# A change to a kernel

A Trainium2 kernel in raw Bass. Each change is traced through the code before it is run; then its result is given, and at the end why.

## The inputs

From the reference program:

~~~python
D_MODEL = 1024
BATCH = 1
SEQ = 1024
DEPTH = 1
EXPAND = 2
D_INNER = EXPAND * D_MODEL
D_CONV = D_INNER // 2
D_RET = D_INNER - D_CONV
RET_HEADS = 4
RET_QK_DIM = 256
RET_V_DIM = D_RET // RET_HEADS
CONV_WIDTH = 31
CHUNK = 128
ROPE_BASE = 10000.0
NORM_EPS = 1e-6
N_IN = 3 * D_CONV + 2 * RET_HEADS * RET_QK_DIM + 2 * D_RET
_first_inputs = first_inputs
_narrow_inputs = first_inputs
CHUNK_2 = 64
D_MIX = D_MODEL
HEAD_DIM = 64
GROUP_W = D_MIX // 4
A_GROUPS = GROUP_W // HEAD_DIM
A_BLOCK = 128
B_HEADS = GROUP_W // HEAD_DIM
B_PREV_CHUNKS = 8
B_BAND = (B_PREV_CHUNKS + 1) * CHUNK_2
REL_CLIP = 128
C_HEADS = GROUP_W // HEAD_DIM
IDX_HEADS = 8
IDX_DIM = 64
TOPK_MAX = 256
Q_BLOCK = 128
T5_BUCKETS = 32
T5_MAX_DIST = 128
N_MEM = 256
M_HEADS = GROUP_W // HEAD_DIM
DEEPNORM_ALPHA = (2 * DEPTH) ** 0.25
DEEPNORM_BETA = (8 * DEPTH) ** -0.25
LN_EPS = 1e-5
D_IN = sum(SPLITS)
_first_inputs_2 = second_inputs
_narrow_inputs_2 = second_inputs
CHUNK_3 = 64
D_FF = 2816
def setup_inputs(seed=0):
    out = dict(first_inputs(seed))
    for name, value in second_inputs(seed + 1).items():
        if name != "x":
            out[name + "_2"] = value
    for name, value in third_inputs(seed + 2).items():
        if name != "x":
            out[name + "_3"] = value
    return out
def setup_inputs(seed=0):
    import zlib
    import numpy as np
    out = dict(_drawn_inputs(seed))
    spreads = {}
    factors = {}
    for name, (base, spread) in spreads.items():
        noise = np.random.default_rng([zlib.crc32(name.encode()), seed]).standard_normal(out[name].shape)
        drawn = base * np.exp(spread * noise) if base else spread * noise
        out[name] = __import__('jax').numpy.asarray(drawn.astype(out[name].dtype))
    for name, factor in factors.items():
        out[name] = (out[name] * factor).astype(out[name].dtype)
    return out
~~~

## The kernel

This version passes the check below. Parts that the changes do not touch are left out, as marked.

~~~python
from contextlib import ExitStack
import numpy as np
import concourse.bass as bass
from concourse import mybir
F32 = mybir.dt.float32
F32R = mybir.dt.float32r
I32 = mybir.dt.int32
ACT = mybir.ActivationFunctionType
ALU = mybir.AluOpType
AXX = mybir.AxisListType.X
P = 128
S = 1024
D = 1024
KT = D // P
TT = S // P
# ... lines 16 to 18 left out
HEADS = 4
# ... lines 20 to 38 left out
T2 = {"a_u": (0, 2), "a_g": (2, 2), "bq": (4, 2), "bk": (6, 2), "bg": (8, 2), "cq": (10, 2), "ck": (12, 2),
# ... lines 40 to 44 left out
        self.eng, self.sem, self.n = eng, sem, 0
# ... lines 46 to 54 left out
def bcast(ap, offset, n, reps=P):
    return bass.AP(ap.tensor, offset, [[0, reps], [1, n]])
def build(nc, a, out):
    top = ExitStack()
    held = []
    def sem(name):
        held.append(nc.alloc_semaphore(name))
        return held[-1]
# ... lines 63 to 66 left out
    def at(kb, name, shape, dt=F32):
        size = 4 * int(np.prod(shape[1:]))
        assert kb * 1024 + size <= 206 * 1024, (name, kb, size)
        return nc.alloc_sbuf_tensor_at(name, shape, dt, offset=17 * 1024 + int(kb * 1024))
    with top:
# ... lines 72 to 74 left out
        ones_row = at(3.5, "ones_row", [1, P])
# ... lines 76 to 79 left out
        pair = [top.enter_context(nc.psum_tensor(f"pair{i}", [P, 2, HALF], F32)) for i in range(4)]
# ... lines 81 to 83 left out
        def flat(pr):
            return pr[:, :, :].rearrange("p a b -> p (a b)")
# ... lines 86 to 115 left out
        with nc.Block() as block:
            @block.sync
            def _(sp):
                sp.dma_start(cols[:], a["cols"]).then_inc(consts_in, 16)
                sp.dma_start(ident[:], a["ident"]).then_inc(consts_in, 16)
                sp.dma_start(adab[:], bcast(a["ada_b"], 0, 3 * D)).then_inc(consts_in, 16)
# ... lines 122 to 127 left out
            def _(act):
# ... lines 129 to 141 left out
                for k in range(KT):
# ... lines 143 to 145 left out
                    nc.scalar.activation(u_raw[:, k % 2, :], flat(pair[(3 + k) % 4]), ACT.Identity,
                                         bias=msum[:, k:k + 1], scale=g1[:, k:k + 1]).then_inc(xt_free, 1)
            @block.vector
            def _(dve):
                chain = Count(dve, dve1)
                nc.vector.memset(mean_w[:], 1.0 / D)
                nc.vector.memset(ones_row[:], 1.0)
# ... lines 153 to 166 left out
                nc.vector.tensor_tensor(mod[:, 0:D], flat(pair[0]), adab[:, 0:D], ALU.add)
                nc.vector.tensor_tensor(mod[:, D:2 * D], flat(pair[1]), adab[:, D:2 * D], ALU.add)
                chain.then(nc.vector.tensor_tensor(gate_bc[:], flat(pair[2]), adab[:, 2 * D:3 * D], ALU.add))
                for i in range(16):
                    chain.mark(nc.vector.tensor_tensor_reduce(
                        out=mod[:, i * P:(i + 1) * P], in0=mod[:, i * P:(i + 1) * P],
                        in1=ident[:], scale=1.0, scalar=0.0, op0=ALU.mult, op1=ALU.add,
                        accum_out=msum[:, i:i + 1]))
                chain.settle()
                nc.vector.scalar_tensor_tensor(g1[:], msum[:, 8:16], 1.0, col("norm_g"), ALU.add,
# ... lines 177 to 224 left out
        def split_tiles(pool, parts, n, ready, hi_ok, split, used, base):
            w_hi, w_lo = parts
            with pool.Fori(0, n // 2) as i:
                for s in range(2):
                    pool.wait_ge(ready[s], i * 16 + (base // 2 + 1) * 16)
                    pool.wait_ge(used, i * 2 + (base + s + 1))
                    nc.gpsimd.tensor_tensor(w_hi[:, s, :, :], wt[:, s, :, :],
                                            ones_col[:].rearrange("p (a b) -> p a b", b=1).broadcast_to([P, KT, P]),
# ... lines 233 to 357 left out
        def first_scalar(act):
# ... lines 359 to 373 left out
            for n in range(N_JOBS):
                if n < GLU:
                    act.wait_ge(job_mm, n + 1)
                    if n % 2 == 0:
# ... lines 378 to 380 left out
                        nc.scalar.activation(sig[:], flat(pair_of(n)), ACT.Sigmoid).then_inc(sig_ok, 1)
                elif n < V0:
# ... lines 383 to 388 left out
                    nc.scalar.activation(qk_st[:, 2 * (i % 2) + s, :], flat(pair_of(n)), ACT.Copy,
# ... lines 390 to 397 left out
                else:
# ... lines 399 to 404 left out
                    nc.scalar.activation(qk_st[:, m % 2, :], flat(pair_of(n)), ACT.Silu).then_inc(evac, 1)
# ... lines 406 to 414 left out
                if n == G0 + 9:
                    act.wait_ge(sq_mm, 1)
                    nc.scalar.activation(inv[:], flat(pair[3]), ACT.Sqrt, bias=eps6[:]).then_inc(std_ok, 1)
# ... lines 418 to 422 left out
        def first_vector(dve):
# ... lines 424 to 426 left out
            def whole_taps(count):
                for i, j in taps[at_tap[0]:at_tap[0] + count]:
# ... lines 429 to 433 left out
                    if j == 0:
                        nc.vector.tensor_scalar(conv_acc[:], x, w, cols[:, bcol + i:bcol + i + 1], ALU.mult,
                                                ALU.add).then_inc(conv_step, 1)
                        continue
                    dst = conv_acc[:] if j < CONV_W - 1 else aT[:, i, PAD:]
                    nc.vector.scalar_tensor_tensor(dst, x, w, conv_acc[:], ALU.mult, ALU.add).then_inc(conv_step, 1)
                at_tap[0] = min(at_tap[0] + count, len(taps))
            def channel_sum():
                dve.wait_ge(conv_step, len(taps))
                for k in range(1, KT):
                    if k > 1:
                        dve.wait_ge(csum_ok, k - 1)
                    nc.vector.tensor_tensor(csum[:], cT[:, 0, :] if k == 1 else csum[:], cT[:, k, :],
                                            ALU.add).then_inc(csum_ok, 1)
            def center():
                dve.wait_ge(mu_mm, 1)
                for k in range(KT):
                    nc.vector.tensor_tensor(cT[:, k, :], cT[:, k, :], flat(pair[2]), ALU.subtract).then_inc(cent_ok, 1)
            def square_sum():
                for k in range(1, KT):
# ... lines 454 to 456 left out
                    nc.vector.tensor_tensor(sqsum[:], sq[0] if k == 1 else sqsum[:], sq[k % 3],
                                            ALU.add).then_inc(sqsum_ok, 1)
# ... lines 459 to 465 left out
            def rotate(i):
# ... lines 467 to 479 left out
                nc.vector.tensor_tensor(x2, x2, rot1[:], ALU.add).then_inc(rot_step, 1)
# ... lines 481 to 488 left out
            for n in range(N_JOBS):
                if n + 2 < N_JOBS:
                    low_part(n + 2)
                if n < GLU and n % 2:
# ... lines 493 to 495 left out
                    nc.vector.tensor_tensor(aT[:, i, PAD:], flat(pair_of(n)), sig[:], ALU.mult).then_inc(evac, 1)
# ... lines 497 to 703 left out
        def ret_vector(dve):
# ... lines 705 to 718 left out
            for c in range(TT):
# ... lines 720 to 729 left out
                if c < TT - 1:
                    for h in range(HEADS):
                        dve.wait_ge(st_mm, HEADS * c + h + 1)
                        st = state[:, h, :, :].rearrange("p d n -> p (d n)")
                        nc.vector.scalar_tensor_tensor(st, st, float(gamma[h] ** P), st_bank[(HEADS * c + h) % 3],
                                                       ALU.mult, ALU.add).then_inc(st_ok, 1)
# ... lines 736 to 754 left out
            for j in range(KT):
# ... lines 756 to 759 left out
                nc.vector.tensor_tensor(ycT[:, j, :], flat(pw_pair[j % 2]), cgate[:, j % 2, :],
# ... lines 761 to 769 left out
        def project_out(tag, lhs, w_tile, w_order, w_loads, res_src, xt, tmp, small, g_bc, b_bc, g_src, b_src, dst,
# ... lines 771 to 851 left out
            def evacuate(act, t):
                act.wait_ge(tr_mm, t + 1)
                nc.scalar.activation((hT[0] if parts else hT)[:, :, t * P:(t + 1) * P],
                                     flat(pair[2]).rearrange("p (k s) -> p k s", s=P), ACT.Copy).then_inc(tr_ok, 1)
            def run_scalar(act, ahead=None):
                for i, (to, src) in enumerate(vecs):
                    act.dma_start(to[:], bcast(src, 0, D)).then_inc(vec_in, 16)
# ... lines 859 to 881 left out
            def run_vector(dve):
# ... lines 883 to 892 left out
                def low_part(t):
                    dve.wait_ge(tr_ok, t + 1)
                    nc.vector.tensor_tensor(hT[1][:, :, t * P:(t + 1) * P],
                                            flat(pair[2]).rearrange("p (k s) -> p k s", s=P),
                                            hT[0][:, :, t * P:(t + 1) * P].bitcast(F32),
                                            ALU.subtract).then_inc(lo_ok, 1)
                for t in range(TT):
                    x_ = xt[:, t % ring, :]
                    y_ = flat(pair[t % 2])
                    dve.wait_ge(out_mm, t + 1)
                    dve.wait_ge(res_in[t % ring], 16 * (t // ring + 1))
                    if first_norm:
# ... lines 905 to 907 left out
                        nc.vector.tensor_tensor(x_, x_, tmp[:], ALU.add).then_inc(res_ok, 1)
# ... lines 909 to 911 left out
                    else:
                        nc.vector.scalar_tensor_tensor(x_, x_, alpha, y_, ALU.mult, ALU.add).then_inc(res_ok, 1)
                        dve.wait_ge(res_ok, t + 1)
                        if bias:
                            chain.then(nc.vector.tensor_tensor(x_, x_, bias[0][:], ALU.add))
# ... lines 917 to 924 left out
                    nc.vector.scalar_tensor_tensor(x_, x_, rv, b_bc[:], ALU.mult, ALU.add).then_inc(h_ok, 1)
# ... lines 926 to 944 left out
        ch_hi, ch_lo, ch_mm, ch_out, h2_lo_ok = (sem(x) for x in ("ch_hi", "ch_lo", "ch_mm", "ch_out", "h2_lo_ok"))
# ... lines 946 to 976 left out
        def out_sync(sp):
# ... lines 978 to 992 left out
            for to, src in ((lg_bc, a["ln_in_g"]), (lb_bc, a["ln_in_b"]), (fg_bc, a["final_g"])):
                sp.dma_start(to[:], bcast(src, 0, D)).then_inc(vec_in, 16)
# ... lines 995 to 1012 left out
            sp.dma_start(b_row[:], bcast(a["b_row2"], 0, N_R2)).then_inc(b_in, 16)
# ... lines 1014 to 1065 left out
        def out_scalar(act):
# ... lines 1067 to 1082 left out
            def evacuate(t):
                act.wait_ge(tr_mm, t + 1)
                nc.scalar.activation(h2_parts[0][:, :, t * P:(t + 1) * P], flat(pair[1]).rearrange("p (k s) -> p k s", s=P),
# ... lines 1086 to 1114 left out
        def out_vector(dve):
            def add(j, t):
# ... lines 1117 to 1120 left out
                nc.vector.tensor_tensor(tmp1[:], flat(bank_of[j]), gate_bc[:], ALU.mult).then_inc(gate_ok, 1)
                dve.wait_ge(gate_ok, t + 1)
                nc.vector.tensor_tensor(xo[j][:], xo[j][:], tmp1[:], ALU.add).then_inc(res_ok, 1)
# ... lines 1124 to 1135 left out
            def finish(j, t):
                dve.wait_ge(cent_ok2, t + 1)
                nc.vector.scalar_tensor_tensor(xo[j][:], xo[j][:], rv1[:, j:j + 1], lb_bc[:], ALU.mult,
                                               ALU.add).then_inc(h_ok, 1)
            def low_part(t):
                dve.wait_ge(tr_ok, t + 1)
                nc.vector.tensor_tensor(h2_parts[1][:, :, t * P:(t + 1) * P],
                                        flat(pair[1]).rearrange("p (k s) -> p k s", s=P),
# ... lines 1144 to 1148 left out
            for g, tokens in enumerate(O_GROUPS):
                at0 = NK * (g + 1)
                if g:
                    for j, t in enumerate(O_GROUPS[g - 1]):
                        out_lows(dve, NK * g + 12 + j)
                        low_part(t)
                out_lows(dve, at0 + 1)
                add(0, tokens[0])
                out_lows(dve, at0 + 2)
                for j, t in enumerate(tokens[1:]):
                    add(j + 1, t)
                out_lows(dve, at0 + 3)
                dve.wait_ge(rms_ok, g + 1)
                nc.vector.reciprocal(rr1, sd1).then_inc(rr_ok, 1)
                dve.wait_ge(rr_ok, g + 1)
                if g == 0:
                    dve.wait_ge(vec_in, 48)
                for j, t in enumerate(tokens):
                    normalize(j, t)
                    out_lows(dve, at0 + 4 + j)
                for j, t in enumerate(tokens):
                    center(j, t)
                    if j == 1:
                        out_lows(dve, at0 + 7)
                dve.wait_ge(sd_ok, g + 1)
                nc.vector.reciprocal(rv1, sd2).then_inc(rv_ok, 1)
                dve.wait_ge(rv_ok, g + 1)
                for j, t in enumerate(tokens):
                    finish(j, t)
                    out_lows(dve, at0 + 8 + j)
            for t in O_GROUPS[-1]:
                low_part(t)
        row2 = at(148, "row2", [P, TT, N_R2])
        kmT = at(172.25, "kmT", [P, 2, MEM])
        vm = at(174.25, "vm", [P, 2, MEM])
        b_row = at(16, "b_row", [P, N_R2])
        tie = at(16, "tie", [P, S])
        counted = at(13, "counted", [P, 2, S], mybir.dt.uint8)
        iws = at(205, "iws", [P, TT, 8])
        small3 = at(205.25, "small3", [P, 80])
        top_i = at(15.5, "top_i", [P, 3, 6], I32)
        top_f = at(15.625, "top_f", [P, 2, 6])
        def chan(name, i=0):
            return T2[name][0] + i
        def chan_at(o):
            if chan("iq") <= o < chan("mq"):
                return 84 + 4 * (o - chan("iq"))
            return 100 if o == chan("ik") else 20 + 4 * (o - chan("mq")) if o >= chan("mq") else 84 + 4 * o
        chT = [at(chan_at(o), f"ch{o}", [P, S]) for o in range(25)]
        relu = at(104, "relu", [P, 2, S])
        mem_sb = at(84, "mem_sb", [P, 2, D])
        memT = at(92, "memT", [P, KT, MEM])
        w_km = at(100, "w_km", [P, 2, D])
        w_vm = at(108, "w_vm", [P, KT, MEM])
        NR0 = 384
        def row_buffers(n):
            width = N_R2 - NR0 if n else NR0
            return (at(116 + KT * width / 256, f"row_hi{n}", [P, KT, width], F32R),
                    at(116, f"row_raw{n}", [P, KT, width]), at(116, f"row_lo{n}", [P, KT, width], F32R))
        w_row = [row_buffers(n) for n in range(2)]
        SC_AT = {t: sum((u + 1) * P for u in range(2, t)) for t in range(2, TT)}
        choice = at(184.5, "choice", [P, sum((u + 1) * P for u in range(2, TT))])
        ch_raw = [wt[:, 0, :, :], wt[:, 1, :, :], at(201, "ch_raw", [P, KT, P])[:]]
        ch_part_lo = [at(kb, f"ch_lo{i}", [P, KT, P], F32R) for i, kb in enumerate((5, 9, 201))]
        ch_part_hi = [at(kb, f"ch_hi{i}", [P, KT, P], F32R) for i, kb in enumerate((177, 104, 108, 176.5, 180.5))]
        mem_in, kv_mm, kv_ok, memT_mm, memT_ok = (sem("mem_in"), sem("kv_mm"), sem("kv_ok"), sem("memT_mm"),
                                                  sem("memT_ok"))
        b_in, wr_in, row_hi, row_lo, row_mm, row_ok, bq_ok, iws_ok = (sem(x) for x in (
            "b_in", "wr_in", "row_hi", "row_lo", "row_mm", "row_ok", "bq_ok", "iws_ok"))
        lg_mm, relu_ok, acc_ok = sem("lg_mm"), sem("relu_ok"), sem("acc_ok")
        corner_set, counts_ok, step_ok, cand_ok, thr_ok, tie_step = (sem("top_" + x) for x in (
            "corner", "counts", "step", "cand", "thr", "tie"))
        QB = [chan("bq"), chan("bq", 1), chan("cq"), chan("cq", 1), chan("mq"), chan("mq", 1)] + \
            [chan("iq", i) for i in range(4)]
        logits = [(t, g) for t in range(2, TT) for g in range(8)]
        groups = [("iq", 4, ACT.Identity, 0.125), ("ik", 1, ACT.Identity, 1.0), ("cg", 2, ACT.Silu, 1.0),
                  ("a_u", 2, ACT.Gelu_apprx_tanh, 1.0), ("a_g", 2, ACT.Silu, 1.0), ("bq", 2, ACT.Identity, 0.125),
                  ("bk", 2, ACT.Identity, 1.0), ("bg", 2, ACT.Silu, 1.0), ("cq", 2, ACT.Identity, 0.125),
                  ("ck", 2, ACT.Identity, 1.0), ("mq", 2, ACT.Identity, 0.125), ("mg", 2, ACT.Silu, 1.0)]
        channels = [(chan(name, i), func, scale) for name, count, func, scale in groups for i in range(count)]
        N_TIES, TIES_AHEAD = 6 * (TT - 2), 36
        N_CH, LATE, FILL = len(channels), 21, (5, 6)
        SGU_AT = 19
# ... lines 1232 to 1242 stand in the diff
        def ch_hi_of(n):
            return ch_part_hi[n if n < 3 else 3 if n % 2 == 0 else 4]
        def channel_weights(sp, n):
            if n >= 3:
                sp.wait_ge(ch_mm, n - 2)
            sp.dma_start(ch_raw[n % 3], a["w_ch2"][channels[n][0], :, :].rearrange("p (k c) -> p k c", k=KT))\
                .then_inc(ch_w[n % 3], 16)
        def channel_high(act, n):
            act.wait_ge(ch_w[n % 3], 16 * (n // 3 + 1))
            if n >= 3:
                act.wait_ge(ch_mm, max(1, n - 1))
            nc.scalar.activation(ch_hi_of(n)[:], ch_raw[n % 3], ACT.Copy).then_inc(ch_hi, 1)
        def channel_step(pe, n, i):
            h, k = divmod(i, KT)
            if i == 0:
                pe.wait_ge(ch_lo, n + 1)
                used = [m for m in range(n) if CH_PAIR[m] == CH_PAIR[n]]
                if used:
                    pe.wait_ge(ch_out, used[-1] + 1)
            last = products(pair[CH_PAIR[n]][:, h, :], [ch_hi_of(n)[:, k, :], ch_part_lo[n % 3][:, k, :]],
                            [x[:, k, h * HALF:(h + 1) * HALF] for x in h2_parts], k, KT)
            if i == 2 * KT - 1:
                last.then_inc(ch_mm, 1)
        def channel(pe, n, h):
            for k in range(KT):
                channel_step(pe, n, h * KT + k)
        def mix_sync(sp):
            for n in range(3, 8):
                channel_weights(sp, n)
            sp.wait_ge(row_mm, TT)
            sp.dma_start(w_row[0][1][:], a["w_row2"][:, :, 0:NR0]).then_inc(wr_in, 16)
            channel_weights(sp, 8)
            channel_weights(sp, 9)
            sp.wait_ge(relu_ok, len(logits))
            sp.wait_ge(acc_ok, len(logits))
            sp.dma_start(mem_sb[:], a["mem"].rearrange("(m p) d -> p m d", p=P)).then_inc(mem_in, 16)
            sp.dma_start(w_km[:], a["w_km"].rearrange("o p k -> p o k")).then_inc(mem_in, 16)
            sp.dma_start(w_vm[:], a["w_vm"]).then_inc(mem_in, 16)
            sp.wait_ge(row_mm, 2 * TT)
# ... lines 1282 to 1288 stand in the diff
            for n in range(N_CH):
# ... lines 1290 to 1296 stand in the diff
                                        ALU.mult).then_inc(a_mixed, 1)
        def row_bank(j):
            return pair[3 * (j % 4 // 2)][:, j % 2, :]
        def row_columns(n):
            return (NR0, N_R2) if n else (0, NR0)
        def mix_tensor(pe):
            def row_projection(step, n):
                c0, c1 = row_columns(n)
                pe.wait_ge(row_lo, step + 1)
                for t in range(TT):
                    j = step * TT + t
                    if t >= 4:
                        pe.wait_ge(row_ok, j - 3)
                    bank = row_bank(j)[:, 0:c1 - c0]
                    for k in range(KT):
                        last = products(bank, [x[:, k, t * P:(t + 1) * P] for x in h2_parts],
                                 [w_row[n][i][:, k, :] for i in (0, 2)], k, KT)
                    last.then_inc(row_mm, 1)
            for n in (3, 4):
                for h in range(2):
                    channel(pe, n, h)
            pe.wait_ge(ch_out, 3)
            row_projection(0, 1)
            pe.wait_ge(ch_out, 5)
            pe.wait_ge(row_ok, TT)
            at_fill = 0
            logit_cols = [sum(logits[m][0] - 1 for m in range(0, n + 1, 2)) for n in range(0, len(logits), 2)]
            for n in range(0, len(logits), 2):
                t, g = logits[n]
                if n >= 2:
                    pe.wait_ge(relu_ok, n - 1)
                for c0 in range(0, (t + 1) * P, HALF):
                    w = min(HALF, (t + 1) * P - c0)
                    for r in (0, 64):
                        last = nc.tensor.matmul(pair[(n + r // 64) % 3][:, c0 // HALF, 0:w],
                                                chT[chan("iq", g // 2)][r:r + 64, t * P:(t + 1) * P],
                                                chT[chan("ik")][r:r + 64, c0:c0 + w], start=True, stop=True)
                        if c0 + w == (t + 1) * P:
                            last.then_inc(lg_mm, 1)
                while at_fill < 4 * KT * (logit_cols[n // 2] - 6) // (logit_cols[-1] - 6):
                    channel_step(pe, FILL[at_fill // (2 * KT)], at_fill % (2 * KT))
                    at_fill += 1
            pe.wait_ge(relu_ok, len(logits))
            pe.wait_ge(ch_out, 7)
            row_projection(1, 0)
            pe.wait_ge(mem_in, 48)
            for m in range(2):
                for k in range(KT):
                    last = nc.tensor.transpose(pair[1 + m][:, k // 4, k % 4 * P:(k % 4 + 1) * P],
                                               mem_sb[:, m, k * P:(k + 1) * P], ident[:])
                last.then_inc(memT_mm, 1)
            pe.wait_ge(memT_ok, 2)
            for o in range(2):
                for k in range(KT):
                    last = nc.tensor.matmul(pair[1][:, o, 0:MEM], w_km[:, o, k * P:(k + 1) * P], memT[:, k, :],
                                            start=(k == 0), stop=(k == KT - 1))
                last.then_inc(kv_mm, 1)
            for m in range(2):
                for k in range(KT):
                    last = nc.tensor.matmul(pair[2][:, m, 0:MEM], memT[:, k, m * P:(m + 1) * P], w_vm[:, k, :],
                                            start=(k == 0), stop=(k == KT - 1))
                last.then_inc(kv_mm, 1)
            pe.wait_ge(row_ok, 2 * TT)
            for n in range(7, SGU_AT):
                if n == 9:
                    pe.wait_ge(kv_ok, 4)
                for h in range(2):
                    channel(pe, n, h)
# ... lines 1365 to 1383 stand in the diff
                    pe.wait_ge(a_mul, n - LATE + 1)
                for h in range(2):
                    channel(pe, n, h)
        def mix_scalar(act):
            def row_high(step, n):
                act.wait_ge(wr_in, 16 * (step + 1))
                nc.scalar.activation(w_row[n][0][:], w_row[n][1][:], ACT.Copy).then_inc(row_hi, 1)
            def evacuate(n):
                o, func, scale = channels[n]
                act.wait_ge(ch_mm, n + 1)
                nc.scalar.activation(chT[o][:], flat(pair[CH_PAIR[n]]), func, bias=col("b_in_2", o),
                                     scale=scale).then_inc(ch_out, 1)
            act.wait_ge(h_ok, TT)
            row_high(0, 1)
            act.wait_ge(bq_ok, 1)
            for n in range(5):
                act.wait_ge(ch_mm, n + 1)
                if n == 0:
                    channel_high(act, 3)
                    channel_high(act, 4)
                if n >= 3:
                    channel_high(act, n + 2)
                evacuate(n)
            for n, (t, g) in enumerate(logits):
                act.wait_ge(lg_mm, n + 1)
                if n >= 2:
                    act.wait_ge(acc_ok, n - 1)
                w = (t + 1) * P
                nc.scalar.activation(relu[:, n % 2, 0:w], flat(pair[n % 3])[:, 0:w], ACT.Relu).then_inc(relu_ok, 1)
                if n == 16:
                    row_high(1, 0)
                if n == 33:
                    act.wait_ge(ch_mm, 6)
                    channel_high(act, 7)
                    evacuate(5)
            act.wait_ge(ch_mm, 7)
            channel_high(act, 8)
            evacuate(6)
            for m in range(2):
                act.wait_ge(memT_mm, m + 1)
                nc.scalar.activation(memT[:, :, m * P:(m + 1) * P],
                                     flat(pair[1 + m]).rearrange("p (k s) -> p k s", s=P), ACT.Copy).then_inc(memT_ok, 1)
            for i in range(4):
                act.wait_ge(kv_mm, i + 1)
                nc.scalar.activation((kmT if i < 2 else vm)[:, i % 2, :], pair[1 + i // 2][:, i % 2, 0:MEM],
                                     ACT.Copy).then_inc(kv_ok, 1)
            act.wait_ge(row_ok, 2 * TT)
            nc.scalar.activation(row2[:, :, 0:MEM], row2[:, :, 0:MEM], ACT.Gelu_apprx_tanh).then_inc(a_gelu, 1)
            for n in range(7, N_CH):
# ... lines 1433 to 1438 stand in the diff
                    act.wait_ge(a_mv, 1)
                    nc.scalar.activation(sda, mva[:, :, 1], ACT.Sqrt, bias=eps5[:]).then_inc(a_sd, 1)
            for n in range(LATE, N_CH):
                evacuate(n)
        def mix_vector(dve):
            chain = Count(dve, a_own)
            ROWS_AT = [2, 4, 5, 6, 7, 9, 10, 11]
            def row_low(step, n):
                dve.wait_ge(row_hi, step + 1)
                nc.vector.tensor_tensor(w_row[n][2][:], w_row[n][1][:], w_row[n][0][:].bitcast(F32),
                                        ALU.subtract).then_inc(row_lo, 1)
            def row_evacuation(step, t):
                c0, c1 = row_columns(1 - step)
                j = step * TT + t
                dve.wait_ge(row_mm, j + 1)
                nc.vector.tensor_tensor(row2[:, t, c0:c1], row_bank(j)[:, 0:c1 - c0], b_row[:, c0:c1],
                                        ALU.add).then_inc(row_ok, 1)
            def gate_statistics():
                dve.wait_ge(a_gelu, 1)
                for t in range(TT):
                    chain.mark(nc.vector.bn_stats(st6a[:, t, :], row2[:, t, 0:MEM]))
                chain.settle()
# ... lines 1461 to 1467 stand in the diff
                    chain.mark(nc.vector.scalar_tensor_tensor(row2[:, t, 0:MEM], row2[:, t, 0:MEM], mva[:, t, 0:1],
                                                              a_g_bc[:], ALU.subtract, ALU.mult))
            def gate_norm():
                dve.wait_ge(a_sd, 1)
                chain.mark(nc.vector.reciprocal(rva, sda))
                chain.settle()
                for t in range(TT):
                    nc.vector.scalar_tensor_tensor(row2[:, t, 0:MEM], row2[:, t, 0:MEM], rva[:, t:t + 1], a_b_bc[:],
# ... lines 1476 to 1484 stand in the diff
                w, at0 = (t + 1) * P, 6 * n + t - 2
                if at0 >= 2:
                    dve.wait_ge(counts_ok, at0 - 1)
                nc.vector.tensor_scalar(counted[:, t % 2, 0:w], scores(t), least, None, op, ALU.add,
                                        accum_out=found[:, t - 2:t - 1]).then_inc(counts_ok, 1)
            for n, o in enumerate(QB):
                last = nc.vector.tensor_scalar(col("b_in_2", o), col("b_in_2", o), 0.125, None, ALU.mult)
            last.then_inc(bq_ok, 1)
            row_low(0, 1)
            dve.wait_ge(b_in, 16)
            dve.wait_ge(h2_out[0], 48)
            dve.wait_ge(h2_out[1], 48)
            for t in range(TT):
                row_evacuation(0, t)
            dve.wait_ge(row_ok, TT)
            nc.vector.tensor_scalar(iws[:], row2[:, :, R2["iw"][0]:N_R2], float(8 ** -0.5), None,
                                    ALU.mult).then_inc(iws_ok, 1)
            dve.wait_ge(iws_ok, 1)
            for n, (t, g) in enumerate(logits):
                w = (t + 1) * P
                sc = scores(t)
                dve.wait_ge(relu_ok, n + 1)
                if g == 0:
                    nc.vector.tensor_scalar(sc, relu[:, n % 2, 0:w], iws[:, t, g:g + 1], None,
                                            ALU.mult).then_inc(acc_ok, 1)
                else:
                    dve.wait_ge(acc_ok, n)
                    nc.vector.scalar_tensor_tensor(sc, relu[:, n % 2, 0:w], iws[:, t, g:g + 1], sc, ALU.mult,
                                                   ALU.add).then_inc(acc_ok, 1)
                if n == 18:
                    row_low(1, 0)
            dve.wait_ge(acc_ok, len(logits))
            for t in range(2, TT):
                last = nc.vector.memset(choice[0:64, SC_AT[t] + t * P + 64:SC_AT[t] + (t + 1) * P], 0.98 * LOWEST)
            last.then_inc(corner_set, 1)
            dve.wait_ge(corner_set, 1)
            found, room = top_f[:, 0, :], top_f[:, 1, :]
            thr, cand, step = top_i[:, 0, :], top_i[:, 1, :], top_i[:, 2, :]
            for t in range(2, TT):
                count(0, t, 0.0, ALU.is_ge)
            dve.wait_ge(counts_ok, 6)
            nc.vector.tensor_scalar(thr, found, TOPK - 0.5, 1.0, ALU.is_ge, ALU.subtract).then_inc(thr_ok, 1)
            dve.wait_ge(thr_ok, 1)
            nc.vector.tensor_scalar(cand, thr, 1 << 30, None, ALU.bitwise_xor).then_inc(cand_ok, 1)
            for n in range(31):
                bit = 30 - n
                dve.wait_ge(cand_ok, n + 1)
                for t in range(2, TT):
                    count(n + 1, t, cand[:, t - 2:t - 1].bitcast(F32), ALU.is_ge)
                    if t in (4, TT - 1) and 2 * n + (t > 4) in ROWS_AT:
                        row_evacuation(1, ROWS_AT.index(2 * n + (t > 4)))
                dve.wait_ge(counts_ok, 6 * (n + 2))
                nc.vector.tensor_scalar(step, found, TOPK - 0.5, float(1 << bit), ALU.is_ge, ALU.mult).then_inc(step_ok, 1)
                dve.wait_ge(step_ok, n + 1)
                dve.wait_ge(thr_ok, n + 1)
                if bit:
                    nc.vector.scalar_tensor_tensor(cand, thr, 1 << (bit - 1), step, ALU.bitwise_xor,
                                                   ALU.bitwise_xor).then_inc(cand_ok, 1)
                nc.vector.tensor_tensor(thr, thr, step, ALU.bitwise_xor).then_inc(thr_ok, 1)
                if n == 8:
                    gate_statistics()
                if n == 22:
                    gate_norm()
                if n in (29, 30):
                    gate_product(n - 29)
            dve.wait_ge(thr_ok, 32)
            for t in range(2, TT):
                count(32, t, thr[:, t - 2:t - 1].bitcast(F32), ALU.is_gt)
            dve.wait_ge(counts_ok, 6 * 33)
            nc.vector.tensor_scalar(room, found, -1.0, float(TOPK), ALU.mult, ALU.add).then_inc(tie_step, 1)
            for n in range(TIES_AHEAD):
                tie_operation(dve, n)
        def tie_operation(dve, n):
            t, i = 2 + n // 6, n % 6
            sc, x = choice[:, SC_AT[t]:SC_AT[t] + (t + 1) * P], tie[:, 0:(t + 1) * P]
            least, room = top_i[:, 0, t - 2:t - 1].bitcast(F32), top_f[:, 1, t - 2:t - 1]
            dve.wait_ge(tie_step, n + 1)
            if i == 0:
                nc.vector.tensor_scalar(x, sc, least, None, ALU.is_equal).then_inc(tie_step, 1)
            elif i == 1:
                nc.vector.tensor_tensor_scan(out=x, data0=ones_col[:].broadcast_to([P, (t + 1) * P]), data1=x, initial=0.0,
                                             op0=ALU.mult, op1=ALU.add).then_inc(tie_step, 1)
# ... lines 1567 to 1581 left out
        def chan_keys(name):
            return lambda h: chT[chan(name, h // 2)][64 * (h % 2):64 * (h % 2) + 64, :]
        def row_values(name):
            at0 = R2[name][0]
            return lambda kt, h: row2[:, kt, at0 + h * 64:at0 + (h + 1) * 64]
        s_x, pt_x = at(36, "s_x", [P, 4, BAND]), at(5, "pt_x", [P, 4, BAND])
        s_c, pt_c = at(100, "s_c", [P, 4, S]), at(20, "pt_c", [P, 4, S])
        group_m = {"q": chan("mq"), "gate": chan("mg"), "out": 6, "span": lambda t: (0, 2), "bias": None, "mask": None,
                   "keys": lambda h: kmT[64 * (h % 2):64 * (h % 2) + 64, h // 2, :],
                   "v": lambda kt, h: vm[:, kt, h * 64:(h + 1) * 64], "s": s_x, "pt": pt_x}
        group_b = {"q": chan("bq"), "gate": chan("bg"), "out": 2, "span": lambda t: (max(0, t - 4), min(t + 1, 5)),
                   "bias": lambda h, t, w: bias_b[h // 2][:, h % 2, BAND - w:BAND], "mask": lambda t: None,
                   "keys": chan_keys("bk"), "v": row_values("bv"), "s": s_x, "pt": pt_x}
        group_c = {"q": chan("cq"), "gate": chan("cg"), "out": 4, "span": lambda t: (0, t + 1),
                   "bias": lambda h, t, w: t5[:, h, S - w:S],
                   "mask": lambda t: choice[:, SC_AT[t]:SC_AT[t] + (t + 1) * P] if t >= 2 else None,
                   "keys": chan_keys("ck"), "v": row_values("cv"), "s": s_c, "pt": pt_c}
# ... lines 1599 to 1631 left out
        def score_view(n, hh):
            b = score_banks(n)
            return flat(pair[hh])[:, b[0] * HALF:b[0] * HALF + width(n)]
        def attend_sync(sp):
# ... lines 1636 to 1638 left out
            sp.wait_ge(a_mixed, 2)
# ... lines 1640 to 1643 left out
        def attend_tensor(pe):
            def scores(n):
# ... lines 1646 to 1653 left out
                for c0 in range(0, width(n), HALF):
                    w = min(HALF, width(n) - c0)
                    for hh in range(2):
                        r = 64 * hh
                        last = nc.tensor.matmul(pair[hh][:, score_banks(n)[c0 // HALF], 0:w],
                                                chT[g["q"] + p][r:r + 64, t * P:(t + 1) * P],
# ... lines 1660 to 1688 left out
            pe.wait_ge(ch_out, N_CH - 2)
            for n in range(N_ITEMS + 2):
                if n < N_ITEMS:
                    scores(n)
                if n == 0:
                    pe.wait_ge(ch_out, N_CH)
# ... lines 1695 to 1724 left out
        def attend_vector(dve):
            def maxima(n, hh):
# ... lines 1727 to 1734 left out
                else:
# ... lines 1736 to 1738 left out
                    if mask is None:
                        nc.vector.tensor_tensor_reduce(out=s_, in0=p_, in1=bias, scale=1.0, scalar=LOWEST,
                                                       op0=ALU.add, op1=ALU.max, accum_out=m_).then_inc(maxed, 1)
                        dve.wait_ge(maxed, biased[n] + hh + 1)
                        dve.sem_inc(drained, 1)
                    else:
                        nc.vector.tensor_tensor(s_, p_, bias, ALU.add).then_inc(drained, 1)
                        dve.wait_ge(drained, biased[n] + hh + 1)
                        dve.wait_ge(tie_step, 1 + 6 * (t - 1))
                        nc.vector.tensor_tensor_reduce(out=s_, in0=s_, in1=mask, scale=1.0, scalar=LOWEST,
                                                       op0=ALU.add, op1=ALU.max, accum_out=m_).then_inc(maxed, 1)
                    dve.wait_ge(maxed, biased[n] + hh + 1)
                    nc.vector.tensor_scalar(nmax[:, i:i + 1], m_, -1.0, None, ALU.mult).then_inc(sc_max, 1)
            def reciprocals(n):
# ... lines 1753 to 1758 left out
                nc.vector.tensor_copy(sums_rep[:, n % 2, :, :], rsum[:, at0:at0 + 2].rearrange(
                    "p (h o) -> p h o", o=1).broadcast_to([P, 2, 64])).then_inc(rs_ok, 1)
            def mix(n):
# ... lines 1762 to 1764 left out
                nc.vector.tensor_tensor(gated_rep[:, n % 2, :], rep_slot(n), chT[g["gate"] + p][:, tok],
# ... lines 1766 to 1913 left out
        with nc.Block() as block:
# ... lines 1915 to 2065 left out
            def _(act):
# ... lines 2067 to 2088 left out
                def rows(n):
# ... lines 2090 to 2092 left out
                    nc.scalar.activation(decay(n), flat(pair[2 + n % 2]), ACT.Copy).then_inc(rows_ok, 1)
# ... lines 2094 to 2099 left out
                for w in range(N_T3):
# ... lines 2101 to 2113 left out
                    nc.scalar.activation(p3[:, P3_ORDER[w], :], flat(p3_pair(w)),
# ... lines 2115 to 2122 left out
                for c in range(TT):
# ... lines 2124 to 2132 left out
                    if c < 4:
                        act.wait_ge(pool_mm, c + 1)
                        nc.scalar.activation(y3T[:, c, :], flat(pair[3]), ACT.Copy,
                                             scale=col("pool_scale", c)).then_inc(pool_ok, 1)
            @block.vector
            def _(dve):
# ... lines 2139 to 2147 left out
                own.then(nc.vector.tensor_tensor(lbs[:, 3, :], lbs[:, 1, :], lbs[:, 2, :], ALU.add))
                own.then(nc.vector.reciprocal(lbs[:, 4, :], lbs[:, 3, :]))
                own.then(nc.vector.tensor_tensor(lbs[:, 5, :], lbs[:, 1, :], lbs[:, 4, :], ALU.mult))
                own.then(nc.vector.tensor_scalar(lbs[:, 6, :], lbs[:, 5, :], -1.0, 1.0, ALU.mult, ALU.add))
                step = Count(dve, win_step)
                dve.wait_ge(c3_in, 48)
                for g, w in enumerate(POOL_WINDOWS):
# ... lines 2155 to 2158 left out
                    while m < w:
                        step.then(nc.vector.tensor_tensor(win[1 - i][:, 16:], win[i][:, 16:],
                                                          win[i][:, 16 - m:16 + S - m], ALU.add))
# ... lines 2162 to 2169 left out
                def forget(h):
                    f = p3[:, FT3 + h, :]
                    dve.wait_ge(p3_out, 6 + 2 * h)
                    nc.vector.tensor_scalar(f, f, lbs[:, 6, h:h + 1], lbs[:, 5, h:h + 1], ALU.mult,
                                            ALU.add).then_inc(forget_ok, 1)
# ... lines 2175 to 2177 left out
                    nc.vector.tensor_scalar(kT3[:, h % 2, :], f, -1.0, 1.0, ALU.mult, ALU.add).then_inc(forget_ok, 1)
                def cumulate(h):
                    f = p3[:, FT3 + h, :]
                    dve.wait_ge(ln_ok, h + 1)
                    for c in range(TT):
                        last = nc.vector.tensor_tensor_scan(out=f[:, c * P:(c + 1) * P],
                                                            data0=ones_col[:].broadcast_to([P, P]),
                                                            data1=f[:, c * P:(c + 1) * P], initial=0.0,
                                                            op0=ALU.mult, op1=ALU.add)
                    last.then_inc(cum_ok, 1)
                    dve.wait_ge(cum_ok, h + 1)
                def difference(n):
# ... lines 2190 to 2198 left out
                    nc.vector.tensor_tensor(e, b, b[:, :, m - 1:m].broadcast_to([P, S // size, size]),
# ... lines 2200 to 2212 left out
                def merge(n):
# ... lines 2214 to 2219 left out
                    if kind == "diag":
                        nc.vector.copy_predicated(score[:, h, :].rearrange("p (c s) -> p c s", s=P),
                                                  masks[:, 0:1, :].broadcast_to([P, TT, P]),
                                                  flat(pair[2 + n % 2]).rearrange("p (c s) -> p c s", s=P))\
# ... lines 2224 to 2228 left out
                    nc.vector.copy_predicated(to, m_.broadcast_to([P, TT, 64 // m, m]),
# ... lines 2230 to 2260 left out
                for c in range(TT):
                    if c < TT - 1:
                        dve.wait_ge(st3_mm, c + 1)
                        dve.wait_ge(o3_mm, c + 1)
                        for h in range(HEADS):
                            nc.vector.scalar_tensor_tensor(state3[:, h, :], state3[:, h, :], elast[:, h, c:c + 1],
                                                           pair[1][:, 0, h * P:(h + 1) * P], ALU.mult,
                                                           ALU.add).then_inc(st3_ok, 1)
# ... lines 2269 to 2299 left out
        with nc.Block() as block:
# ... lines 2301 to 2313 left out
            def _(pool):
                pool.sem_inc(up_split, 2)
                for n in range(4):
# ... lines 2317 to 2320 left out
                    nc.gpsimd.tensor_tensor(w_hi, wt[:, n % 2, :, :], ones_col[:].rearrange(
                        "p (a b) -> p a b", b=1).broadcast_to([P, KT, P]), ALU.mult).then_inc(up_hi, 1)
# ... lines 2323 to 2349 left out
            def _(act):
# ... lines 2351 to 2353 left out
                with act.Fori(0, FT // 2) as i:
                    for j in range(4):
                        act.wait_ge(up_mm, i * 4 + (j + 3))
                        act.wait_ge(g_ok, i * 2 + (j // 2 + 1))
                        nc.scalar.activation(ua[:, j, :], flat(pair[up_pairs[j]]), ACT.Identity,
# ... lines 2359 to 2365 left out
            def _(dve):
# ... lines 2367 to 2371 left out
                with dve.Fori(0, FT // 2) as i:
                    for j in range(4):
                        dve.wait_ge(lin_ok, i * 4 + (j + 1))
                        nc.vector.scalar_tensor_tensor(ua[:, j, 1:], flat(pair[up_pairs[j]])[:, 0:S - 1],
                                                       cols[:, bass.ds(i * 4 + (w0 + 2 * FT + j), 1)], ua[:, j, 1:],
                                                       ALU.mult, ALU.add).then_inc(cv_step, 1)
                        dve.wait_ge(cv_step, i * 4 + (j + 1))
                        nc.vector.scalar_tensor_tensor(ua[:, j, 2:], flat(pair[up_pairs[j]])[:, 0:S - 2],
                                                       cols[:, bass.ds(i * 4 + (w0 + j), 1)], ua[:, j, 2:],
                                                       ALU.mult, ALU.add).then_inc(up_free, 1)
# ... lines 2382 to 2400 left out
        with nc.Block() as block:
# ... lines 2402 to 2421 left out
            def _(act):
                act.dma_start(lg_d[:], bcast(a["ln2_g"], 0, D)).then_inc(dn_vec, 16)
                act.dma_start(lb_d[:], bcast(a["ln2_b"], 0, D)).then_inc(dn_vec, 16)
# ... lines 2425 to 2487 left out
            def _(dve):
                chain = Count(dve, dn_own)
                for g in range(2):
                    tiles = range(g * NG, (g + 1) * NG)
                    dve.wait_ge(xd_in[g], 16 * NG)
                    for t in tiles:
                        dve.wait_ge(dn_mm, t + 1)
                        nc.vector.scalar_tensor_tensor(xd[:, t, :], xd[:, t, :], ALPHA, flat(pair[t % NG]), ALU.mult,
                                                       ALU.add).then_inc(dn_res, 1)
# ... lines 2497 to 2514 left out
                    for t in tiles:
                        nc.vector.scalar_tensor_tensor(xd[:, t, :], xd[:, t, :], rv_d[:, t % NG:t % NG + 1], lb_d[:],
                                                       ALU.mult, ALU.add).then_inc(dn_h, 1)
# ... lines 2518 to 2530 left out
def shape_constants():
# ... lines 2532 to 2547 left out
    return {
        "ident": np.eye(P, dtype=f), "cosT": np.cos(theta).astype(f), "sinT": np.sin(theta).astype(f),
        "ret_mask": mask.astype(f), "qk_dec": np.concatenate([qdec, kdec], 1).astype(f),
        "levels": lev, "pool_inv": np.ascontiguousarray(np.broadcast_to(inv[None], (P, 4, 16))),
    }
def layout(x):
# ... lines 2554 to 2556 left out
    seg = dict(zip("a_u a_v a_g bq bk bv bg cq ck cv cg iq ik iw mq mg".split(), zip(cut[:-1], cut[1:])))
    def pick(m, names):
        return np.concatenate([m[..., seg[n][0]:seg[n][1]] for n in names], axis=-1)
    chan = ["a_u", "a_g", "bq", "bk", "bg", "cq", "ck", "cg", "iq", "mq", "mg", "ik", "ik"]
# ... lines 2561 to 2566 left out
    packed = {
# ... lines 2568 to 2571 left out
        "b_in_2": columns(pick(b2, chan)), "pool_scale": columns(x["pool_scale_3"][0]),
# ... lines 2573 to 2577 left out
    sent = {
# ... lines 2579 to 2584 left out
        "w_ch2": tiled(pick(w2, chan)), "w_row2": rows(pick(w2, row)), "b_row2": pick(b2, row)[None],
        "a_ln_g": x["a_ln_g_2"], "a_ln_b": x["a_ln_b_2"],
        "a_wsT": x["a_ws_2"][0].transpose(2, 0, 1), "a_bs": x["a_bs_2"][0].reshape(1, -1),
# ... lines 2588 to 2608 left out
~~~

## The check

Each version is built for the chip and then run in the instruction-level simulator with its race detector on. The run must end, and the outputs must be finite and agree with the reference within bounds. A version can fail by a data race, a semaphore race, a deadlock, NaN or inf, wrong values, a read of memory that it has not written, or a refusal by the build. The simulator fills memory that was never written with NaN and refuses most reads of bytes that still belong to an earlier tile.

## Change 1, to the kernel above

~~~diff
--- before.py
+++ after.py
@@ -1232,11 +1232,11 @@
         CH_PAIR = [2, 0, 3, 1, 2, 3, 3] + [n % 4 for n in range(7, SGU_AT)] + [2, 3, 0, 1, 2, 3]
         mixedT = at(52, "mixedT", [P, KT, S])
         wsT = at(136, "wsT", [P, HEADS, P])
-        a_row = at(138, "a_row", [1, HEADS * P])
+        a_bias = at(138, "a_bias", [P, 2, P])
         a_g_bc = at(132, "a_g_bc", [P, MEM])
         a_b_bc = at(133, "a_b_bc", [P, MEM])
-        a_in, a_gelu, a_sd, a_mv, a_v_ok, a_mm, a_own, ws_ok, a_mul, a_mixed = (sem(x) for x in (
-            "a_in", "a_gelu", "a_sd", "a_mv", "a_v_ok", "a_mm", "a_own", "ws_ok", "a_mul", "a_mixed"))
+        a_in, a_gelu, a_sd, a_mv, a_v_ok, a_mm, a_own, ws_ok, a_mul, a_ug, a_mixed = (sem(x) for x in (
+            "a_in", "a_gelu", "a_sd", "a_mv", "a_v_ok", "a_mm", "a_own", "ws_ok", "a_mul", "a_ug", "a_mixed"))
         st6a = small3[:, 0:48].rearrange("p (t s) -> p t s", s=6)
         mva = small3[:, 48:64].rearrange("p (t s) -> p t s", s=2)
         sda, rva = small3[:, 64:72], small3[:, 72:80]
@@ -1282,7 +1282,9 @@
             sp.dma_start(a_g_bc[:], bcast(a["a_ln_g"], 0, MEM)).then_inc(a_in, 16)
             sp.dma_start(a_b_bc[:], bcast(a["a_ln_b"], 0, MEM)).then_inc(a_in, 16)
             sp.dma_start(wsT[:], a["a_wsT"]).then_inc(a_in, 16)
-            sp.dma_start(a_row[:], a["a_bs"]).then_inc(a_in, 16)
+            for g in range(HEADS):
+                r = 64 * (g % 2)
+                sp.dma_start(a_bias[r:r + 64, g // 2, :], bcast(a["a_bs"], g * P, P, 64)).then_inc(a_in, 16)
             for n in range(10, N_CH):
                 channel_weights(sp, n)
         def mix_gpsimd(pool):
@@ -1290,7 +1292,13 @@
                 pool.wait_ge(ch_hi, n + 1)
                 nc.gpsimd.tensor_tensor(ch_part_lo[n % 3][:], ch_raw[n % 3], ch_hi_of(n)[:].bitcast(F32),
                                         ALU.subtract).then_inc(ch_lo, 1)
+                if n == 13:
+                    pool.wait_ge(ch_out, 11)
+                    for c in range(2):
+                        g = chT[chan("a_g", c)][:]
+                        nc.gpsimd.tensor_tensor(g, chT[chan("a_u", c)][:], g, ALU.mult).then_inc(a_ug, 1)
             pool.wait_ge(ch_mm, N_CH)
+            pool.wait_ge(a_ug, 2)
             for c in range(2):
                 pool.wait_ge(a_mul, c + 1)
                 nc.gpsimd.tensor_tensor(mixedT[:, c, :], chT[chan("a_u", c)][:], chT[chan("a_g", c)][:],
@@ -1365,19 +1373,13 @@
             pe.wait_ge(ws_ok, 1)
             pe.wait_ge(ch_out, 18)
             for c in range(2):
-                for half in range(2):
-                    for i in range(2):
-                        g = 2 * c + i
-                        nc.tensor.matmul(pair[c][64 * i:64 * i + 64, half, :], ones_row[:, 0:64],
-                                         a_row[:, g * P:(g + 1) * P].rearrange("p (o s) -> p o s", o=1).broadcast_to(
-                                             [1, 4, P]), start=True, stop=False)
                 for t in range(TT):
                     pe.wait_ge(a_v_ok, t + 1)
                     for i in range(2):
                         g = 2 * c + i
                         last = nc.tensor.matmul(pair[c][64 * i:64 * i + 64, t // 4, t % 4 * P:(t % 4 + 1) * P],
-                                                row2[:, t, g * 64:(g + 1) * 64], wsT[:, g, :], start=False,
-                                                stop=(t % 4 == 3))
+                                                row2[:, t, g * 64:(g + 1) * 64], wsT[:, g, :],
+                                                start=(t % 4 == 0), stop=(t % 4 == 3))
                 last.then_inc(a_mm, 1)
             for n in range(SGU_AT, N_CH):
                 if n in (LATE, LATE + 1):
@@ -1433,6 +1435,8 @@
                 act.wait_ge(ch_mm, n + 1)
                 if n + 2 < N_CH:
                     channel_high(act, n + 2)
+                if channels[n][0] == chan("ck", 1):
+                    act.wait_ge(a_mul, 2)
                 if n < LATE:
                     evacuate(n)
                 if n == 12:
@@ -1461,7 +1465,7 @@
                 for t in range(TT):
                     last = nc.vector.bn_aggr(mva[:, t, :], st6a[:, t, :])
                 last.then_inc(a_mv, 1)
-                dve.wait_ge(a_in, 64)
+                dve.wait_ge(a_in, 16 * (3 + HEADS))
                 nc.vector.memset(wsT[64:128, :, 0:64], 0.0).then_inc(ws_ok, 1)
                 dve.wait_ge(a_mv, 1)
                 for t in range(TT):
@@ -1476,9 +1480,10 @@
                                                    ALU.mult, ALU.add).then_inc(a_v_ok, 1)
             def gate_product(c):
                 dve.wait_ge(a_mm, c + 1)
-                dve.wait_ge(ch_out, 9)
-                u = chT[chan("a_u", c)][:]
-                nc.vector.tensor_tensor(u, flat(pair[c]), u, ALU.mult).then_inc(a_mul, 1)
+                dve.wait_ge(a_ug, 2)
+                nc.vector.tensor_tensor(chT[chan("a_u", c)][:].rearrange("p (t s) -> p t s", s=P),
+                                        flat(pair[c]).rearrange("p (t s) -> p t s", s=P),
+                                        a_bias[:, c:c + 1, :].broadcast_to([P, TT, P]), ALU.add).then_inc(a_mul, 1)
             def scores(t):
                 return choice[:, SC_AT[t]:SC_AT[t] + (t + 1) * P]
             def count(n, t, least, op):
~~~

### Trace

1. The hunks in order.
 - `a_row` [1, 512] at 138 becomes `a_bias` [P, 2, P] at 138; semaphore `a_ug` is new.
 - Sync: one load of `a_bs` becomes four broadcast loads into 64-partition halves, all on `a_in`.
 - GpSimd: at n == 13, after `ch_out` 11, `a_g` becomes `a_u * a_g` for two channels, incrementing `a_ug`. A wait on `a_ug` 2 precedes the mix.
 - PE: the bias matmuls go; the gate matmuls take `start=(t % 4 == 0)`.
 - Scalar: a wait on `a_mul` 2 before evacuating `ck` 1.
 - Vector: the `a_in` wait changes from 64 to 16 * 7. `gate_product` adds PSUM and `a_bias` into `a_u`, after `a_ug` 2 instead of `ch_out` 9.

2. Space and earlier tenants of 138. `a_bias` takes 2 * 128 * 4 = 1024 bytes, so 138..139; the old row reserved 2048. With `row2` filling 148..172.25, N_R2 is 24.25 * 1024 / 32 = 776. The row weight buffers thus reach 116 + 12 + 12 = 140 or 116 + 12.25 + 12.25 = 140.5 and cover 138 on all partitions. Are they dead when the loads land? The loads follow `sp.wait_ge(row_mm, 2 * TT)`, so both row projections have finished reading and every split that fed them is done. Closed.

3. Load contents. `bcast(a["a_bs"], g * P, P, 64)` is `[[0, 64], [1, 128]]` at offset 128g. The destination `a_bias[r:r + 64, g // 2, :]` is also [64, 128]. g = 0 goes to partitions 0..63 slot 0, g = 1 to 64..127 slot 0, g = 2 to 0..63 slot 1, g = 3 to 64..127 slot 1. All 128 x 2 x 128 elements are written. The matmul puts g = 2c + i on partitions 64i of `pair[c]`, so slot c matches. The old row repeated the same 128 values over each block of 128 columns, as the new `broadcast_to([P, TT, P])` does.

4. The count on `a_in`. Three loads remain (`a_g_bc`, `a_b_bc`, `wsT`) plus four: 7 * 16 = 112, which is `16 * (3 + HEADS)`. The Trainium skill's page on DMA says only the full count means that all data landed; the wait is for the full total, so completion order among the seven does not matter. Vector passes it in `gate_statistics` at n = 8, long before `gate_product` at n = 29 and 30.

5. PSUM without the bias seed. Do the blocks t = 1, 2, 3 add onto stale channel results? For c = 0, i = 0: t = 0 starts on columns 0..127 of half 0, partitions 0..63. The Trainium skill's PSUM page says a starting matmul clears written-bits over the whole 2 KiB bank in the quadrants that it writes. So columns 128..511 there have clear bits, and t = 1 with start=False overwrites; so do t = 2 and 3. t = 4 starts half 1, and t = 7 ends it. i = 1 writes partitions 64..127, which are other quadrants, so its start does not disturb i = 0. Each block is written once, so no real accumulation is lost. `pair[0]` and `pair[1]` were last used by n = 16 and 17, and `ch_out` 18 covers both evacuations. No stale value remains.

6. GpSimd product. Channel order: iq 0..3, ik 4, cg 5..6, a_u 7..8, a_g 9..10, bq 11..12, bk 13..14, bg 15..16, cq 17..18, ck 19..20, mq 21..22, mg 23..24. `ch_out` 11 means evacuations 0..10, in the order in which Scalar issues them, so both a_u and a_g are written. At n = 13 GpSimd has already waited for `ch_hi` 14, issued at Scalar's n = 11, after evacuate(10); this wait cannot depend on later GpSimd work. Operands are SBUF fp32, legal for GpSimd, with output equal to one input elementwise. `a_g` at 92..100 overlaps `memT`, but PE starts channel 9 only after `kv_ok` 4, and its matmul follows memT's last read, so that tenant is gone.

7. Who reads and overwrites a_u? GpSimd reads it and then raises `a_ug`; Vector waits `a_ug` 2 before writing it, which also orders it after Scalar's evacuations through `ch_out` 11. The final mix waits `a_ug` 2 for its own writes of a_g and `a_mul` c + 1 for a_u. The value is (mix + bias) * (u * g), the former product reassociated.

8. The Vector operand. in0 is `flat(pair[c])` viewed [128, 8, 128] from PSUM, in1 is SBUF, so only one PSUM input. The broadcast over dim 1 has the form that the passing `masks[:, 0:1, :].broadcast_to([P, TT, P])` uses. Reading `pair[0]` may overlap PE writing `pair[1]`, which are different banks. PE's next use of pair 0 is n = 21, behind `a_mul` 1, and pair 1 at n = 22 behind `a_mul` 2.

9. Overwriting `a_bias`. `ck` 1 is o = 13, at 84 + 52 = 136..140, over wsT and `a_bias`. It is n = 20. Formerly `ch_mm` sufficed because PE was the reader; now Vector reads. The new wait on `a_mul` 2 stands before `evacuate(20)`, so both products are done. `ck` 0 at 132..136 does not touch 138.

10. Does that wait close a cycle? `a_mul` 2 needs `a_mm` 2, `a_ug` 2 and Vector's loop. `a_mm` needs `ch_out` 18 and `a_v_ok` 8, from evacuate(17) and gate_norm, which needs Scalar's n = 12. All precede Scalar's n = 20. PE does a_mm before channel 19. Channel 20 needs its low part, whose high part was made at n = 18. Vector at n = 29 and 30 waits on nothing from n = 20. PE then stalls on channel 23 or 24 at most for `ch_out` 20 or 21, released after `a_mul` 2. `channel_high(22)` is issued before the wait. No cycle.

11. Semaphores: `a_ug` has one incrementing engine and totals 2, waited in full; `a_mul` totals 2 from Vector. The removed bias matmuls carried no waits.

12. Forecast: no fault was found. The riskiest new access is Vector's late read of `a_bias` against Scalar's `ck` 1 evacuation, closed by `act.wait_ge(a_mul, 2)`; second is the reliance on bank-wide clearing of written-bits, closed by `start=(t % 4 == 0)`. The version should pass.

Verdict before the run: it passes the check (chance of passing: 90 in 100).

### Result

The version passed the check. It also gave the right result on a Trainium2 chip.

## Why change 1 passed

A near version failed with a data race:

~~~text
RaceCondition: Single-core race (core 0)
WRITE(ch13_461) without proper synchronization with prior op READ(a_bias_496) which is DVE instruction #1203, but this WRITE is only synchronized with DVE instructions through #1139.
Prior Instruction I-12639 : DVE TensorTensor wait:S[a_ug]>=2 out=[dt.float32@ch0_448_set:[[1024, 128], [1, 1024]]] in=[dt.float32@pair0_set:[[1024, 128], [1, 1024]], dt.float32@a_bias_496_set:[[256, 128], [0, 8], [1, 128]]] op=AluOpType.add  update:S[a_mul]++1
[cut]
~~~

From that version to this one:

~~~diff
--- before.py
+++ after.py
@@ -1436,4 +1436,6 @@
                 if n + 2 < N_CH:
                     channel_high(act, n + 2)
+                if channels[n][0] == chan("ck", 1):
+                    act.wait_ge(a_mul, 2)
                 if n < LATE:
                     evacuate(n)
~~~

It holds because Scalar waits for both gate products before it reuses the bytes that they read. The change moves the bias from PE, whose matmuls read `a_row`, to Vector, which reads `a_bias` in `gate_product` at n = 29 and 30.

`a_bias` is 1024 bytes at 138. The tile of `chan("ck", 1)` is `ch13` at `chan_at(13)` = 84 + 52 = 136, 4096 bytes, so it covers 136 to 140 and all of `a_bias`. Scalar evacuates it at n = 20.

When PE was the reader, `act.wait_ge(ch_mm, n + 1)` sufficed, since PE issues the gate matmuls before that channel. It says nothing about Vector's later add. Each add raises `a_mul` once, and `act.wait_ge(a_mul, 2)` stands before `evacuate(n)`.

The near version lacks only those two lines. Its message names the pair: a write of `ch13_461` against Vector's `a_bias_496` read in I-12639, the c = 0 add (`pair0`, out `ch0`), instruction #1203, while the write was ordered only through #1139.

The rule comes from the code's offsets and the message: a write needs a wait or a barrier that follows the last reader of the overlapped bytes, when that reader is on another engine.

The trace in hindsight. The forecast was right. Step 9 decided it: `ck` 1 at 136..140 over `a_bias`, n = 20, closed by the `a_mul` wait. The near run confirms that pair and direction.

Step 10 has one false sentence: "PE then stalls on channel 23 or 24 at most for `ch_out` 20 or 21, released after `a_mul` 2". Channel 23 waits for `ch_out` 20, which evacuate(19) supplies before the `a_mul` wait; only `ch_out` 21, for channel 24, follows it. PE is also held earlier, at channels 21 and 22 by `a_mul` 1 and 2. Its conclusion of no cycle stands.

The pass settles the cycle and step 5's bank-clearing doubt in the simulator; the right chip result agrees. Step 2's 776 is inferred from offsets, not printed.

To carry over. When a change moves a read of a shared buffer to another engine, find every later tile that overlaps its bytes and check that a wait or a barrier orders the overwriting engine after the new reader; a wait that covered the old reader's engine may not.
